# A change to a kernel

A Trainium2 kernel in Tile. Each change is traced through the code before it is run; then its result is given, and at the end why.

## The inputs

From the reference program:

~~~python
D_MODEL = 1024
BATCH = 1
SEQ = 256
DEPTH = 2
N_MIXERS = 2
N_MLA_LAYERS = (DEPTH + 1) // 2
N_SB_LAYERS = DEPTH // 2
BLOCK_Q = 128
EPS = 1e-6
MLA_HEADS = 8
MLA_Q_LORA = 384
MLA_KV_LORA = 256
MLA_NOPE = 128
MLA_ROPE = 64
MLA_V = 128
ROPE_THETA = 10000.0
POS_OFFSET_MAX = 4096
SB_HEADS = 8
SB_HEAD_DIM = D_MODEL // SB_HEADS
MEM_LEN = 256
MEM_HEADS = 4
MEM_HEAD_DIM = 128
D_FF = 4 * D_MODEL
NEG_BIG = -1e30
N_A_LAYERS = DEPTH // 2
N_B_LAYERS = DEPTH - N_A_LAYERS
ALPHA = (2.0 * DEPTH) ** 0.25
BETA = (8.0 * DEPTH) ** -0.25
LN_EPS = 1e-5
NEG_INF = -1e30
RET_HEADS = 4
RET_QK_DIM = D_MODEL // RET_HEADS
RET_V_DIM = 2 * D_MODEL // RET_HEADS
RET_CHUNK = 128
RET_IN = 2 * RET_HEADS * RET_QK_DIM + 2 * RET_HEADS * RET_V_DIM
NSA_HEADS = 16
NSA_GROUPS = 4
NSA_REP = NSA_HEADS // NSA_GROUPS
NSA_HEAD_DIM = D_MODEL // NSA_HEADS
N_BRANCH = 3
CMP_STRIDE = 16
CMP_LEN = 2 * CMP_STRIDE
CMP_HIDDEN = 256
SLC_BLOCK = 64
SLC_TOPK = 16
WINDOW = 512
Q_BLOCK = 128
def setup_inputs(seed=0):
    out = dict(first_inputs(seed))
    for name, value in second_inputs(seed + 1).items():
        if name != "x":
            out[name + "_2"] = value
    return out
def setup_inputs(seed=0):
    import zlib
    import numpy as np
    out = dict(_drawn_inputs(seed))
    spreads = {}
    factors = {'norm_mix': 3.725,
     'norm_cross': 8.0,
     'norm_mem': 7.554,
     'mla_g_q': 8.0,
     'mla_g_kv': 5.909,
     'ada_b_2': 3.32,
     'kv_ada_b_2': 29.213,
     'cmp_pe_2': 8.0,
     'cmp_b1_2': 62.566}
    for name, (base, spread) in spreads.items():
        noise = np.random.default_rng([zlib.crc32(name.encode()), seed]).standard_normal(out[name].shape)
        drawn = base * np.exp(spread * noise) if base else spread * noise
        out[name] = jnp.asarray(drawn.astype(out[name].dtype))
    for name, factor in factors.items():
        out[name] = (out[name] * factor).astype(out[name].dtype)
    return out
~~~

## The kernel

This version passes the check below. Parts that the changes do not touch are left out, as marked.

~~~python
import math
from contextlib import ExitStack
import numpy as np
import concourse.bass as bass
from concourse import mybir
F32 = mybir.dt.float32
F32R = mybir.dt.float32r
F16 = mybir.dt.float16
I32 = mybir.dt.int32
U32 = mybir.dt.uint32
AF = mybir.ActivationFunctionType
ALU = mybir.AluOpType
AX = mybir.AxisListType
PSUM = bass.MemoryType.PSUM
P = 128
S = 256
D = 1024
KT = D // P
# ... lines 19 to 36 left out
STAGES = ("mla", "cross0", "mlp0", "sb", "cross1", "mlp1", "final", "ret", "peer0", "nsa", "peer1")
# ... lines 38 to 44 left out
def _grans(blocks):
    n, p, c = blocks.shape
    per = 1024 // c
    g = -(-n // per)
    if g * per != n:
        blocks = np.concatenate([blocks, np.zeros((g * per - n, p, c), blocks.dtype)], axis=0)
    return np.ascontiguousarray(blocks.reshape(g, per, p, c).transpose(0, 2, 1, 3).reshape(g, p, 1024))
# ... lines 52 to 82 left out
    cols, arrs, at = {}, [], 0
# ... lines 84 to 114 left out
def _vectors(a):
# ... lines 116 to 125 left out
    at = 0
# ... lines 127 to 129 left out
    return np.ascontiguousarray(np.concatenate([v for _, v in parts], axis=1))
def pack(a):
# ... lines 132 to 190 left out
    for i in range(2):
# ... lines 192 to 195 left out
        o[f"peer_u{i}"] = np.ascontiguousarray(u.transpose(1, 3, 2, 0).reshape(NK, P, D))
# ... lines 197 to 200 left out
class Stream:
    def __init__(self, k, plan):
        self.k = k
        self.grans = [g for _, gs in plan for g in gs]
        self.names = [name for name, gs in plan for _ in gs]
# ... lines 206 to 210 left out
        self.at = 0
# ... lines 212 to 222 left out
    def _conv(self):
# ... lines 224 to 226 left out
        h = k.stream.tile([P, 1024], F32R, name="wh", bufs=CONV_BUFS)
        l = k.stream.tile([P, 1024], F32R, name="wl", bufs=CONV_BUFS)
# ... lines 229 to 247 left out
    def block(self, name, cols):
        if self.col + cols > 1024:
            self.skip()
        if self.col == 0:
            self.conv.pop(self.at - 1, None)
            self.k.tick()
            self.ahead()
            self.k.run_posts()
        assert self.names[self.at] == name, (self.names[self.at], name)
        h, l = self.conv[self.at]
        c = self.col
        self.col += cols
        if self.col == 1024:
            self.col = 0
            self.at += 1
        return h[:, c:c + cols], l[:, c:c + cols]
# ... lines 264 to 267 left out
class TileSum:
    def __init__(self, k, ps, n, lag=2):
        self.k, self.ps, self.n, self.lag = k, ps, n, lag
    def square(self, i, src):
        sq = self.k.act.tile([P, S], F32, name="sq", bufs=SQ_BUFS)
        self.k.nc.scalar.activation(sq, src, AF.Square)
        self.add(i, sq)
    def add(self, i, x):
        k = self.k
        if i == 0:
            self.acc = x
        elif i < self.n - 1:
            prev = self.acc
            if i == 1:
                self.acc = k.act.tile([P, S], F32, name="acc", bufs=2)
            k.nc.gpsimd.tensor_tensor(self.acc, prev, x, op=ALU.add)
        if i == self.n - 2 and self.ps is not None:
            k.later(self.total, self.lag)
        if i == self.n - 1:
            self.x = x
            if self.ps is not None:
                k.later(self.last)
# ... lines 290 to 293 left out
class Kern:
# ... lines 295 to 311 left out
        self.nc.scalar.preload_act_table_set("natural_log_exp_and_others")
    def post(self, f):
        self.posts.append(f)
    def run_posts(self):
        p, self.posts = self.posts, []
        for f in p:
            f()
    def later(self, f, tiles=1):
        self.defer.append([tiles, f])
    def due(self, cap=3):
        for d in self.defer:
            d[0] -= 1
        run = []
        while self.defer and self.defer[0][0] <= 0 and len(run) < cap:
            run.append(self.defer.pop(0)[1])
        return run
    def flush(self):
        d, self.defer = self.defer, []
        for _, f in d:
            f()
    def c(self, name):
        a, b = self.ccols[name]
        return self.const[:, a:b]
    def v(self, name, i):
        a, b = VEC[name]
        assert a + i < b
        return self.vec[:, a + i:a + i + 1]
    def mm3(self, ps, wh, wl, xh, xl, start, stop):
        mm = self.nc.tensor.matmul
# ... lines 341 to 346 stand in the diff
            t = psum.tile([P, 2, S], F32, name=tag)
            banks.append(t)
        mm = self.nc.tensor.matmul
        done = 0
        if self.ws.at == 0:
            self.ws._conv()
            self.ws.rest()
        for i in range(kt):
            d = self.due(2)
            self.run_posts()
            while pre and done < min(i + look, kt):
                pre(done)
                done += 1
                if self.ws.at == 0 and done == 2:
                    self.ws._conv()
                    self.ws.rest()
            self.run_posts()
            for n in range(GROUP):
                wh, wl = self.ws.block(name, P)
                o = banks[n // 2][:, n % 2, :]
                kw = dict(skip_group_check=True)
                mm(o, wh, xh[:, i, :], start=i == 0 and n % 2 == 0, stop=False, **kw)
                mm(o, wh, xl[:, i, :], start=False, stop=False, **kw)
                mm(o, wl, xh[:, i, :], start=False, stop=i == kt - 1, **kw)
            for f in d:
                f()
            if hook:
                hook(i)
        for n in range(GROUP):
            evac(n, banks[n // 2][:, n % 2, :])
    def lin_t(self, name, xh, xl, kt, nt, evac, psum=None, tag="lin", first=0):
        self.run_posts()
        for n in range(first, nt):
            ps = (psum or self.ps).tile([P, S], F32, name=tag)
            d = self.due()
            for i in range(kt):
                wh, wl = self.ws.block(name, P)
                self.mm3(ps, wh, wl, xh[:, i, :], xl[:, i, :], i == 0, i == kt - 1)
# ... lines 385 to 387 left out
    def lin_v(self, name, xh, xl, kt, cg, evac):
        mm = self.nc.tensor.matmul
        self.run_posts()
        for g in range(cg):
# ... lines 392 to 396 left out
            for i in range(kt):
                wh, wl = self.ws.block(name, 512)
                for b in range(2):
                    t = slice(b * P, (b + 1) * P)
                    mm(pt[b], xh[:, i, t], wh, start=i == 0, stop=False)
                    mm(pt[b], xl[:, i, t], wh, start=False, stop=False)
                    mm(pt[b], xh[:, i, t], wl, start=False, stop=i == kt - 1)
# ... lines 404 to 407 left out
    def split(self, h, l, src, scale=None):
        vec = self.nc.vector
        self.run_posts()
        if scale is None:
            self.nc.scalar.activation(h, src, AF.Copy)
            self.post(lambda: vec.tensor_tensor(l, src, h.bitcast(F32), op=ALU.subtract))
        else:
            self.nc.scalar.activation(h, src, AF.Copy, scale=scale)
            self.post(lambda: vec.scalar_tensor_tensor(l, src, scale, h.bitcast(F32), op0=ALU.mult, op1=ALU.subtract))
    def rstd(self, ps, n, eps, pool, name, width=S, out=None):
        nc = self.nc
        v = pool.tile([P, width], F32, name="meanc", bufs=1)
        nc.vector.tensor_scalar(v, ps, 1.0 / n, eps, op0=ALU.mult, op1=ALU.add)
        return self.rstd_of(v, pool, name, width, out)
    def rstd_of(self, v, pool, name, width=S, out=None, tmp=None):
# ... lines 423 to 433 left out
        nc.vector.scalar_tensor_tensor(r, t, 1.5, y, op0=ALU.add, op1=ALU.mult)
# ... lines 435 to 449 left out
    def early_load(self, u):
        x = lambda c0, c1: self.nc.sync.dma_start(self.X[:, c0:c1, :], self.a["xT"][:, c0:c1, :])
# ... lines 452 to 472 left out
    def open_ps(self, turns=True):
        self.turns = turns
        es = ExitStack()
        self.ps = es.enter_context(self.tc.tile_pool(name="ps", bufs=3, space=PSUM, reuse_waits="tile"))
        return es
    def rope_table(self, room):
# ... lines 479 to 484 left out
        c1 = 6.28125
        rest = TWO_PI - c1
# ... lines 487 to 491 left out
        v.tensor_scalar(t, ang, 1.0 / TWO_PI, pht, op0=ALU.mult, op1=ALU.add)
        v.tensor_scalar(t, t, 12582912.0, None, op0=ALU.add)
        yield
        self.mem_load()
        v.tensor_scalar(t, t, -12582912.0, None, op0=ALU.add)
        for cst in (c1, c2, c3):
            v.scalar_tensor_tensor(ang, t, -cst, ang, op0=ALU.mult, op1=ALU.add)
        nc.sync.dma_start(self.const, self.a["consts"])
        yield
        v.tensor_scalar(ang, ang, ph, None, op0=ALU.add)
# ... lines 502 to 511 left out
        nc.scalar.activation(e, self.crow, AF.Exp, scale=-1.0)
        yield
        nc.scalar.activation(e, e, AF.Ln, bias=1.0)
        yield
        nc.scalar.activation(e, e, AF.Exp, scale=-1.0)
        nc.vector.tensor_tensor(self.crow, self.crow, e, op=ALU.mult)
    def ada_gen(self):
        nc, pool = self.nc, self.adap
        yield from self.silu_c()
        yield
        crow = self.crow
        tiles = {}
        for j in range(112 + 2):
            if j < 112:
                t = pool.tile([P, D], F32, name="adaw", bufs=3)
                nc.sync.dma_start(t, self.a["ada"][j])
                tiles[j] = t
            if j >= 2:
                t = tiles.pop(j - 2)
                nc.vector.tensor_tensor_reduce(out=t, in0=t, in1=crow, scale=1.0, scalar=0.0,
                                               op0=ALU.mult, op1=ALU.add, accum_out=self.mod[:, j - 2:j - 1])
            yield
            if j % 4:
                yield
        a, b = VEC["ada_b"][0], VEC["kv_ada_b"][1]
        nc.vector.tensor_tensor(self.mod, self.mod, self.vec[:, a:b], op=ALU.add)
        for c0 in (8, 32, 48 + 8, 48 + 32, 96 + 8):
            nc.vector.tensor_scalar(self.mod[:, c0:c0 + 8], self.mod[:, c0:c0 + 8], 1.0, None, op0=ALU.add)
    def norm_begin(self, gname, gi, kts=KT, tag="x", pool=None, bank="sum"):
# ... lines 541 to 548 stand in the diff
        return st
    def norm_tile(self, st, n, src):
        st["sum"].square(n, src)
        if st["g"]:
            self.split(st["h"][:, n, :], st["l"][:, n, :], src, self.v(st["g"], st["gi"] + n))
    def norm_finish(self, st, n, name, out=None, flush=True):
        if flush:
            self.flush()
        return self.rstd(st["ps"], n, EPS, self.act, name, out=out)
    def resid(self, name, oh, ol, kt, nxt, scale=None, pre=None):
        nc = self.nc
        def evac(n, ps):
            x = self.X[:, n, :]
            if scale is None:
                nc.vector.tensor_tensor(x, ps, x, op=ALU.add)
            else:
                t = self.act.tile([P, S], F32, name="modt", bufs=2)
                nc.vector.tensor_tensor(t, ps, scale, op=ALU.mult)
                nc.vector.tensor_tensor(x, t, x, op=ALU.add)
            if nxt is not None:
                self.norm_tile(nxt, n, x)
        if pre:
            self.lin_head(name, oh, ol, kt, evac, self.ps, "lin", pre=pre, look=1)
        self.lin_t(name, oh, ol, kt, KT, evac, first=GROUP if pre else 0)
    def late(self, st, n, name, flush=True):
        box = {}
        def get():
            if "r" not in box:
                box["r"] = self.norm_finish(st, n, name, flush=flush)
            return box["r"]
        return get
    def soft_causal(self, ps, scale, pool, sb=3):
# ... lines 581 to 585 left out
        for i, sl in enumerate((slice(0, P), slice(P, 384))):
            nc.vector.tensor_tensor_reduce(out=s[:, sl], in0=ps[:, sl], in1=cm[:, sl], scale=1.0, scalar=-3e38,
                                           op0=ALU.add, op1=ALU.max, accum_out=mx[:, i:i + 1])
# ... lines 589 to 602 left out
    def transp(self, s, n, pool, name="pT", tb=2):
# ... lines 604 to 608 left out
        nc.scalar.copy(r, pt[:, :n * P])
        return r
    def out_bank(self):
        self.run_posts()
# ... lines 613 to 615 left out
        mm = self.nc.tensor.matmul
# ... lines 617 to 650 left out
    def mla(self):
        nc, tc, ps = self.nc, self.tc, self.ps
        st = self.norm_begin("norm_mix", 0, bank="s")
        rs = self.late(st, D, "rs", flush=False)
        with tc.tile_pool(name="mla", bufs=1, reuse_waits="tile") as mp:
# ... lines 656 to 664 left out
            def evac(n, p):
# ... lines 666 to 671 left out
                else:
                    nc.scalar.copy(kpe, p)
            def lat_norms(n):
                if n == 4:
                    self.run_posts()
# ... lines 677 to 683 left out
                    nc.vector.tensor_scalar(v, v, EPS, None, op0=ALU.add)
# ... lines 685 to 695 left out
            def evac_v(g, b, p):
                if g == 0 and b == 0:
                    pk = self.bank("o", [P, S])
                    nc.tensor.matmul(pk, self.c("dup"), kpe, start=True, stop=True)
                    nc.scalar.copy(krot, pk)
# ... lines 701 to 725 left out
            pipe = self.Pipe([lambda h, _: scores(*h), lambda h, s: self.soft_norm(*s), lambda h, s: tr(h, s),
                              lambda h, t: out(h[0], t)], (1, 1, 1))
            for h in range(H_MLA):
                dst = []
                for j in range(3):
                    t = mp.tile([P, S], F32, name=f"qk{j}", bufs=2)
                    dst.append(t)
                def evac_q(n, p):
                    nc.vector.tensor_tensor(dst[n], p, (rq, rqcs)[n], op=ALU.mult)
                def evac_k(n, p):
                    nc.vector.tensor_tensor(dst[2], p, rr["k"], op=ALU.mult)
                self.lin_t("mla_heads", cq["h"], cq["l"], 3, 2, evac_q)
                self.lin_t("mla_heads", ckv["h"], ckv["l"], 2, 1, evac_k)
                self.later(lambda h=h, dst=dst: pipe.push((h, dst)), 2)
            self.flush()
            self.iota_table()
            self.bg.append(pipe.gen())
            self.mem_v(0)
            pipe.drain()
            self.nxt = self.norm_begin("norm_cross", 0)
            self.resid("mla_o", oh, ol, KT, self.nxt)
    def mem_load(self):
        self.memn = self.mempool.tile([P, KT, S], F32, name="memn")
        self.nc.sync.dma_start(self.memn, self.a["memT"])
    def mem_k(self, i, hook=None):
        nc = self.nc
        mp = self.mempool
        mk = self.memkv.tile([P, 4, S], F32, name="memk", bufs=2)
        if i == 0:
# ... lines 755 to 761 stand in the diff
            if i == 0:
                self.norm_tile(st, n, self.memn[:, n, :])
            else:
                self.split(st["h"][:, n, :], st["l"][:, n, :], self.memn[:, n, :], self.v("norm_mem", i * KT + n))
        def evac_k(n, p):
            nc.scalar.copy(mk[:, n, :], p)
        self.lin_head(f"xa_k{i}", st["h"], st["l"], KT, evac_k, self.ps, "lin", pre=pre, hook=hook)
        if self.mem_r is None:
            self.mem_r = self.norm_finish(st, D, "memr", self.mempool)
            self.mem_col = self.mempool.tile([P, 2], F32, name="memcol")
        for n in range(4):
            nc.gpsimd.tensor_tensor(mk[:, n, :], mk[:, n, :], self.mem_r, op=ALU.mult)
    def cols(self, r, dst):
        pt = self.bank("t", [P, 512])
        for j in range(2):
            self.nc.tensor.transpose(pt[:, j * P:(j + 1) * P], r[:, j * P:(j + 1) * P], self.ident)
        self.nc.vector.tensor_copy(dst, pt.rearrange("p (j k) -> p j k", k=P)[:, :2, 0])
    def mem_v(self, i):
        mv = self.memkv.tile([P, 2, 512], F32, name="memv", bufs=2)
        self.mv = getattr(self, "mv", []) + [mv]
        def evac_v(g, b, p):
            self.nc.scalar.activation(mv[:, b, :], p, AF.Copy, scale=self.mem_col[:, b:b + 1])
        self.lin_v(f"xa_v{i}", self.mst[i]["h"], self.mst[i]["l"], KT, 1, evac_v)
    def cross(self, i):
        nc, tc = self.nc, self.tc
        st = self.nxt
        rs = self.late(st, D, "rs")
        mm = nc.tensor.matmul
        scale = P ** -0.5
        with tc.tile_pool(name="cross", bufs=1, reuse_waits="tile") as mp:
# ... lines 792 to 811 left out
            def tr(h, s):
# ... lines 813 to 818 left out
                nc.scalar.copy(r, pt)
# ... lines 820 to 825 left out
            pipe = self.Pipe([lambda h, _: scores(*h), lambda h, s: norm(*s), lambda h, s: tr(h, s),
# ... lines 827 to 840 left out
    def mlp(self, i):
        nc, tc = self.nc, self.tc
        st = self.nxt
        rs = self.late(st, D, "rs")
        with tc.tile_pool(name="mlp", bufs=1, reuse_waits="tile") as mp:
# ... lines 846 to 864 left out
    def sb(self):
        nc, tc = self.nc, self.tc
        st = self.nxt
        rs = self.late(st, D, "rs")
        mm = nc.tensor.matmul
        scale = P ** -0.5
        with tc.tile_pool(name="sb", bufs=1, reuse_waits="tile") as mp:
# ... lines 872 to 882 left out
            def scores(h, qk):
# ... lines 884 to 894 left out
                nc.vector.scalar_tensor_tensor(sp, z, 0.0, e, op0=ALU.max, op1=ALU.add)
                for c0 in (0, 256):
                    nc.gpsimd.affine_select(sp[:, c0:c0 + P], sp[:, c0:c0 + P], pattern=[[1, P]],
# ... lines 898 to 907 left out
            def weights(z, p):
                nc.vector.tensor_tensor(z, z, p[:, :384], op=ALU.subtract)
                for c0 in (0, 256):
                    nc.gpsimd.affine_select(z[:, c0:c0 + P], z[:, c0:c0 + P], pattern=[[1, P]],
                                            compare_op=ALU.is_gt, fill=NEG, base=0, channel_multiplier=-1)
                nc.scalar.activation(z, z, AF.Exp)
                return z
            def out(h, a):
                c = slice(h * P, (h + 1) * P)
                o = self.pv(a, V[:, 0, c], V[:, 1, c])
                self.split(oh[:, h, :], ol[:, h, :], o)
            pipe = self.Pipe([lambda h, _: scores(*h), lambda h, s: sums(h, s), lambda h, t: weights(*t),
                              lambda h, t: out(h[0], t)], (2, 1, 2))
            for h in range(8):
                dst = []
                for j in range(2):
                    t = mp.tile([P, S], F32, name=f"qk{j}", bufs=2)
                    dst.append(t)
                def evac(n, p):
                    nc.vector.tensor_tensor(dst[n], p, box["r"], op=ALU.mult)
                    self.later(pipe.run if n == 0 else lambda h=h, dst=dst: pipe.push((h, dst)))
                self.lin_t("sb_qk", st["h"], st["l"], KT, 2, evac)
            self.flush()
            self.nxt = self.norm_begin("norm_cross", KT)
            self.resid("sb_o", oh, ol, KT, self.nxt, pre=pipe.pre(1, lambda e: e[0]))
    def modcol(self, base, n):
        return self.mod[:, base + n:base + n + 1]
    def modulate(self, h, l, src, sc, sh, n, eng=None):
        t = self.act.tile([P, S], F32, name="modt", bufs=2)
        (eng or self.nc.vector).tensor_scalar(t, src, self.modcol(sc, n), self.modcol(sh, n), op0=ALU.mult, op1=ALU.add)
        self.split(h, l, t)
    def final(self):
        nc = self.nc
# ... lines 941 to 949 stand in the diff
    def scale_x(self):
        for n in range(KT):
            x = self.X[:, n, :]
            self.nc.gpsimd.tensor_scalar(x, x, ALPHA, None, op0=ALU.mult)
# ... lines 954 to 960 stand in the diff
            cos, sin = tab[:, 0:S], tab[:, S:2 * S]
            V = mp.tile([P, 2, 2048], F32, name="V")
            gate = mp.tile([P, 16, S], F32, name="gate")
            yh = mp.tile([P, 16, S], F32R, name="yh")
            yl = mp.tile([P, 16, S], F32R, name="yl")
            def evac_v(g, b, p):
                m = mp.tile([P, 1], F32, name="vm", bufs=4)
                v = V[:, b, g * 512:(g + 1) * 512]
                nc.scalar.activation(v, p, AF.Copy, accum_out=m)
                nc.vector.tensor_scalar(m, m, 1.0 / RET_DV, None, op0=ALU.mult)
                nc.vector.tensor_scalar(v, v, m, None, op0=ALU.subtract)
            self.lin_v("ret_v", xh, xl, KT, 4, evac_v)
            self.lin_t("ret_g", xh, xl, KT, 16, lambda n, p: nc.scalar.activation(gate[:, n, :], p, AF.Silu))
            self.logexp()
            def scores(h, qk):
                q, k = qk
                p = self.bank("s", [P, 512])
                for j in range(2):
                    mm(p[:, 0:256], k[:, j, 0:P], q[:, j, :], start=j == 0, stop=j == 1)
                for j in range(2):
                    mm(p[:, 256:384], k[:, j, P:], q[:, j, P:], start=j == 0, stop=j == 1)
                a = mp.tile([P, 384], F32, name="a", bufs=2)
                nc.vector.tensor_tensor(a, p[:, :384], tab[:, 512 + h * 384:512 + (h + 1) * 384], op=ALU.mult)
                return a
            def out(h, a):
                sums = TileSum(self, None, 4)
                for d in range(4):
                    c = slice(h * 512 + d * P, h * 512 + (d + 1) * P)
                    o = self.pv(a, V[:, 0, c], V[:, 1, c])
# ... lines 990 to 1001 left out
            pipe = self.Pipe([lambda h, _: scores(*h), lambda h, s: out(h[0], s), lambda h, t: norm(h[0], t)], (1, 2))
            ready = []
            for h in range(RET_H):
# ... lines 1005 to 1007 left out
                def evac(n, p):
                    self.later(ready.pop() if n == 0 and ready else pipe.run)
                    nc.scalar.copy(raw[:, n, :], p)
                    if n % 2 == 0:
                        return
                    dst = (q, k)[n // 2]
# ... lines 1014 to 1016 left out
                    nc.vector.tensor_mul(dst[:, 0, :], x1, cos)
                    eng = nc.gpsimd if n == 1 else nc.vector
                    eng.tensor_mul(t1, x2, sin)
                    nc.vector.tensor_mul(dst[:, 1, :], x1, sin)
                    eng.tensor_mul(t2, x2, cos)
                    nc.vector.tensor_tensor(dst[:, 0, :], dst[:, 0, :], t1, op=ALU.subtract)
                    nc.vector.tensor_tensor(dst[:, 1, :], dst[:, 1, :], t2, op=ALU.add)
                self.lin_t("ret_qk", xh, xl, KT, 4, evac)
# ... lines 1025 to 1027 left out
    def ln_cols(self):
        nc = self.nc
        t = self.cp.tile([P, 9, KT], F32, name="lnab")
        self.lnab = {"final": (t[:, 8, :], self.mod[:, 0:KT])}
# ... lines 1032 to 1034 left out
        for j, (c, sc, sh) in enumerate(((0, 32, 24), (1, 104, 96), (1, 56, 48), (2, 80, 72))):
# ... lines 1036 to 1039 left out
            nc.vector.tensor_tensor(t[:, 2 * j + 1, :], t[:, 2 * j + 1, :], self.mod[:, sh:sh + KT], op=ALU.add)
            self.lnab[sc, sh] = t[:, 2 * j, :], t[:, 2 * j + 1, :]
        ab = self.cp.tile([P, 2, 3 * KT], F32, name="lnx")
        for i, c0 in enumerate((g0, b0)):
            nc.vector.tensor_scalar(ab[:, i, :], self.vec[:, c0:c0 + 3 * KT], ALPHA, None, op0=ALU.mult)
# ... lines 1045 to 1047 left out
    def ln_in(self, n, ps, layer, which):
        x = self.X[:, n, :]
        self.nc.vector.scalar_tensor_tensor(x, ps, self.modcol(layer * 48 + which * 24 + 16, n), x,
                                            op0=ALU.mult, op1=ALU.add)
        self.ln_s.add(n, x)
        self.ln_q.square(n, x)
    def ln_stats(self):
# ... lines 1055 to 1063 left out
        nc.vector.tensor_scalar(m2, m2, 0.0, LN_EPS, op0=ALU.max, op1=ALU.add)
        self.ln_r = self.rstd_of(m2, self.act, "rs")
    def ln_resid(self, name, yh, yl, kt, layer, which, pre=None):
        self.ln_begin(self.bank("sum", [P, S]), self.bank("s", [P, S]))
        evac = lambda n, p: self.ln_in(n, p, layer, which)
        self.lin_head(name, yh, yl, kt, evac, self.ps, "lin", pre=pre, look=1)
        self.lin_t(name, yh, yl, kt, KT, evac, first=GROUP)
# ... lines 1071 to 1074 left out
    def ln_map(self, n, h, l, ab):
# ... lines 1076 to 1079 left out
        nc.scalar.activation(h[:, n, :], x, AF.Identity, scale=a, bias=b)
        def rest():
            nc.vector.tensor_scalar(t, x, a, b, op0=ALU.mult, op1=ALU.add)
            nc.vector.tensor_tensor(l[:, n, :], t, h[:, n, :].bitcast(F32), op=ALU.subtract)
        self.post(rest)
    def ln_maps(self, *dst):
        for i, (h, l, ab) in enumerate(dst):
            for n in range(KT):
                if i == 0:
                    self.ln_tile(n)
                self.run_posts()
                self.ln_map(n, h, l, ab)
        self.run_posts()
    def ln_x(self, n, c):
        x = self.X[:, n, :]
        i = c * KT + n
        self.nc.gpsimd.tensor_scalar(x, x, self.lnx[:, 0, i:i + 1], self.lnx[:, 1, i:i + 1], op0=ALU.mult, op1=ALU.add)
    def ln_store(self, c, store):
        nc = self.nc
        for n in range(KT):
            x = self.X[:, n, :]
            self.ln_tile(n)
            if n % 2:
                nc.scalar.activation(x, x, AF.Identity, scale=self.v("ln_g", c * KT + n), bias=self.v("ln_b", c * KT + n))
            else:
                nc.vector.tensor_scalar(x, x, self.v("ln_g", c * KT + n), self.v("ln_b", c * KT + n),
                                        op0=ALU.mult, op1=ALU.add)
            store(n)
    def peer(self, layer):
# ... lines 1109 to 1116 stand in the diff
        self.ps_es.close()
        gp = es.enter_context(tc.tile_pool(name="peerg", bufs=1, reuse_waits="tile"))
        G0 = gp.tile([P, PART, S], F32, name="G0")
        rt = es.enter_context(tc.tile_pool(name="route", bufs=1, reuse_waits="tile"))
        i1T = rt.tile([P, S], F16, name="i1T")
        i2T = rt.tile([P, S], F16, name="i2T")
        wT = rt.tile([P, 2, S], F16, name="wT")
        pu = es.enter_context(tc.tile_pool(name="pu", bufs=2, space=PSUM, reuse_waits="tile"))
        pw = es.enter_context(tc.tile_pool(name="pw", bufs=2, space=PSUM, reuse_waits="tile"))
        iota = self.c("iota")
        tk = ExitStack()
        tp = tk.enter_context(tc.tile_pool(name="topk", bufs=1, reuse_waits="tile"))
        pe = tk.enter_context(tc.tile_pool(name="pe", bufs=2, space=PSUM, reuse_waits="tile"))
        keys = tp.tile([P, 16, NK], F32, name="keys")
        nc.scalar.dma_start(keys, self.a[f"peer_k{layer}"])
        sv, si = [], []
        for b in range(2):
            t = tp.tile([P, 16, TOPK], F32, name=f"sv{b}")
            sv.append(t)
            t = tp.tile([P, 16, TOPK], U32, name=f"si{b}")
            si.append(t)
        work = []
        def top16(vals, idx, src):
            nc.vector.max(vals[:, 0:8], src)
            nc.vector.max_index(idx[:, 0:8], vals[:, 0:8], src)
            nc.vector.match_replace(src, vals[:, 0:8], src, -3e38)
            nc.vector.max(vals[:, 8:16], src)
            nc.vector.max_index(idx[:, 8:16], vals[:, 8:16], src)
        spt = {}
        def evac_q(n, p):
            q = tp.tile([P, S], F32, name="q", bufs=2)
            nc.scalar.copy(q, p)
            def score():
# ... lines 1150 to 1156 left out
                if n % 4 == 3:
                    for b in range(2):
                        s = tp.tile([P, 4, NK], F32, name=f"sc{b}", bufs=3)
                        nc.scalar.copy(s.rearrange("p a b -> p (a b)"), spt[b])
# ... lines 1161 to 1170 left out
        def route():
            done = 0
            while done < 32:
                n = 2 if self.ws.next_conv % SHARE == 0 else 1
# ... lines 1175 to 1183 left out
            for b in range(2):
                s2 = sv[b].rearrange("p (h c) k -> p h c k", c=2)
                nc.vector.tensor_copy(sif[b], si[b])
                for hs in (slice(0, 4), slice(4, 8)):
                    nc.gpsimd.tensor_tensor(comb[b][:, hs], s2[:, hs, 0, :].unsqueeze(3).to_broadcast([P, 4, TOPK, TOPK]),
                                            s2[:, hs, 1, :].unsqueeze(2).to_broadcast([P, 4, TOPK, TOPK]), op=ALU.add)
# ... lines 1190 to 1200 left out
            for j in range(2):
# ... lines 1202 to 1215 left out
                for b in range(2):
                    nc.vector.tensor_reduce(ix[j][b], ohf[b], axis=AX.X, op=ALU.add)
# ... lines 1218 to 1222 left out
            yield
            for b in range(2):
                nc.scalar.activation(w[b], w[b], AF.Exp)
            yield
            for b in range(2):
                nc.vector.tensor_reduce(sm[b], w[b], axis=AX.X, op=ALU.add)
                nc.vector.reciprocal(sm[b], sm[b])
                nc.vector.tensor_tensor(w[b], w[b], sm[b].unsqueeze(2).to_broadcast([P, 8, TOPK]), op=ALU.mult)
            yield
            yield
            pt = []
            for b in range(2):
                t = pw.tile([P, 512], F32, name="w")
                pt.append(t)
                for i, src in enumerate((ix[0][b], ix[1][b], w[b].rearrange("p h k -> p (h k)"))):
                    nc.tensor.transpose(t[:, i * P:(i + 1) * P], src, self.ident)
            yield
            for b in range(2):
                cols = slice(b * P, (b + 1) * P)
                t = pt[b]
                nc.scalar.copy(i1T[:, cols], t[:, 0:P])
                nc.scalar.copy(i2T[:, cols], t[:, P:2 * P])
                ws = tp.tile([P, P], F32, name="wscaled", bufs=1)
                nc.scalar.activation(ws, t[:, 2 * P:3 * P], AF.Copy, scale=W_SCALE)
                nc.scalar.copy(wT[:, 0, cols], ws)
                nc.vector.tensor_tensor(wT[:, 1, cols], ws, wT[:, 0, cols], op=ALU.subtract)
            yield
        self.bg.append(route())
        share, self.pool_share = self.pool_share, SHARE
# ... lines 1252 to 1268 stand in the diff
            live = {}
            def build(i):
                ts = slice(i * TB, (i + 1) * TB)
                A = ab.tile([P, P, TB], F16, name="A", bufs=2)
                E = ab.tile([P, PART, TB], F16, name="E", bufs=1)
                nc.vector.tensor_tensor(E, self.iota8[:, part * PART:(part + 1) * PART, :],
                                        i2T[:, ts].unsqueeze(1).to_broadcast([P, PART, TB]), op=ALU.is_equal)
                nc.vector.tensor_tensor(A, self.iota8, i1T[:, ts].unsqueeze(1).to_broadcast([P, P, TB]), op=ALU.is_equal)
                B = ab.tile([P, 2, PART, TB], F16, name="B", bufs=2)
                for j in range(2):
                    nc.vector.tensor_tensor(B[:, j], E, wT[:, j, ts].unsqueeze(1).to_broadcast([P, PART, TB]), op=ALU.mult)
                live[i] = A, B
            def product(i):
                A, B = live.pop(i)
                pt = pw.tile([P, TB, PART], F32, name="w")
                for t in range(TB):
                    for j in range(2):
                        mm(pt[:, t, :], A[:, :, t], B[:, j, :, t], start=j == 0, stop=j == 1)
                live[i] = pt
            def scale(i):
                pc = live.pop(i).rearrange("p t c -> p c t")
                for (G, m, c0) in segs:
                    g = G[:, 0:m, i * TB:(i + 1) * TB]
                    nc.vector.scalar_tensor_tensor(g, pc[:, c0:c0 + m, :], 1.0 / W_SCALE, g, op0=ALU.mult, op1=ALU.mult)
            for i in range(n + 2):
                if i >= 1 and i - 1 < n:
                    product(i - 1)
                if i >= 2:
                    scale(i - 2)
# ... lines 1298 to 1300 left out
        u_chunks(0, PART, G0)
# ... lines 1302 to 1310 left out
        def v_chunks(G, n, first, last):
# ... lines 1312 to 1319 left out
            for c in range(0, n, 2):
                gh, gl = sp.pop(c)
                for j in range(2):
                    wh, wl = self.ws.block(f"peer_v{layer}", D)
                    if j == 0:
                        prep(c + 2)
                    for d in range(KT):
# ... lines 1327 to 1330 left out
                        mm(o, wh[:, ds], gh[:, j, :], start=fst and d % 2 == 0, stop=False, skip_group_check=True)
                        mm(o, wh[:, ds], gl[:, j, :], start=False, stop=False, skip_group_check=True)
                        mm(o, wl[:, ds], gh[:, j, :], start=False, stop=lst, skip_group_check=True)
        LATE = PART - EARLY
        self.pool_share = 1
        self.bg.append(w_gen(0, [(G0, PART, 0)], ab))
        u_chunks(PART, PART + EARLY, G1)
        self.drain_bg()
        self.pool_share = share
        v_chunks(G0, LATE, True, False)
        u_chunks(PART + EARLY, 2 * PART, G0)
        self.pool_share = 1
        self.bg.append(w_gen(1, [(G1, EARLY, 0), (G0, LATE, EARLY)], ab))
        v_chunks(G0[:, LATE:, :], EARLY, False, False)
        self.drain_bg()
        self.pool_share = share
        self.logexp()
        v_chunks(G1, EARLY, False, False)
        v_chunks(G0, LATE, False, True)
        pss = []
        for j in range(2):
            t = pw.tile([P, S], F32, name="w")
            pss.append(t)
        self.ln_begin(*pss)
        for n in range(KT):
            self.ln_in(n, vo[n // 2][:, n % 2, :], layer, 1)
        self.ln_stats()
        es.close()
    def nsa(self):
        nc, tc = self.nc, self.tc
        mm = nc.tensor.matmul
        with ExitStack() as es:
# ... lines 1363 to 1375 stand in the diff
            Z = []
            for c in range(2):
                z = mp.tile([P, NSA_G, CMP_N, 16], F32, name=f"Z{c}")
                Z.append(z)
            kT = mp.tile([P, 2, 2, 2, S], F32, name="kT")
            nc.gpsimd.memset(kT, 0.0)
            vp = mp.tile([P, 2, 2, NSA_G, P], F32, name="vp")
            nc.gpsimd.memset(vp, 0.0)
            hid = mp.tile([P, 2, 2, NSA_G, CMP_N], F32, name="hid")
            kc = mp.tile([P, 2, 2, CMP_N], F32, name="kc")
            nc.gpsimd.memset(kc, 0.0)
            vc = mp.tile([CMP_N, NSA_G, P], F32, name="vc")
            nc.gpsimd.memset(vc, 0.0)
            gates = mp.tile([P, 2, 48], F32, name="gates")
            pe0 = VEC["cmp_pe"][0]
            def windows(src, lo, par):
                base = src[lo:lo + 64, par:par + 1]
                return bass.AP(tensor=base.tensor, offset=base.offset, ap=[list(base.ap[0]), [16, CMP_N], [2, 16]])
            def zbuild(c, p, swapped):
                for e in range(2):
                    for par in range(2):
                        src = nat[:, c * 2 + p, :] if e == par else swapped
                        lo = par * 64
                        pe = self.vec[lo:lo + 64, pe0 + c * 16:pe0 + c * 16 + 16]
                        nc.vector.tensor_tensor(Z[c][lo:lo + 64, 2 * p + e], windows(src, lo, par),
                                                pe.unsqueeze(1).to_broadcast([64, CMP_N, 16]), op=ALU.add)
            def evac_k(n, p):
                if n < 4:
                    nc.scalar.copy(nat[:, n, :], p)
# ... lines 1405 to 1409 left out
                else:
                    for e in range(2):
                        r = slice(e * 64, (e + 1) * 64)
                        nc.scalar.copy(kT[r, (n - 4) // 2, n % 2, e, :], p[r])
            self.lin_head("nsa_k", kh, kl, KT, evac_k, self.ps, "lin")
            self.lin_t("nsa_k", kh, kl, KT, 8, evac_k, first=GROUP)
            def evac_v(g, b, p):
                pr = p.rearrange("p (b g f) -> p b g f", b=2, g=NSA_G)
                for e in range(2):
                    nc.scalar.copy(vp[:, b, :, e::2, e * 64:(e + 1) * 64], pr[:, :, e::2, :])
            self.lin_v("nsa_v", kh, kl, KT, 1, evac_v)
            pg = self.ps.tile([P, 2, 256], F32, name="lin")
            for i in range(KT):
                wh, wl = self.ws.block("nsa_gate", P)
                for b in range(2):
                    t = slice(b * P, (b + 1) * P)
                    kw = dict(skip_group_check=True)
                    mm(pg[:, b, :48], h1[0][:, i, t], wh[:, :48], start=i == 0 and b == 0, stop=False, **kw)
                    mm(pg[:, b, :48], h1[1][:, i, t], wh[:, :48], start=False, stop=False, **kw)
                    mm(pg[:, b, :48], h1[0][:, i, t], wl[:, :48], start=False, stop=i == KT - 1, **kw)
            nc.scalar.activation(gates, pg[:, :, :48], AF.Sigmoid)
            for c in range(2):
                for ht in range(2):
# ... lines 1433 to 1435 left out
                    nc.scalar.activation(hid[:, c, ht].rearrange("p g n -> p (g n)"), p, AF.Gelu_apprx_tanh,
# ... lines 1437 to 1448 left out
            oh = mp.tile([P, KT, S], F32R, name="kh")
            ol = mp.tile([P, KT, S], F32R, name="kl")
# ... lines 1451 to 1455 left out
            def cmp_soft(j, q):
# ... lines 1457 to 1464 left out
                for e in range(2):
                    nc.vector.tensor_tensor(s[:, e], ps[:, e, :, :CMP_N], cneg, op=ALU.add)
# ... lines 1467 to 1471 left out
                nc.vector.tensor_reduce(mx, sf, axis=AX.X, op=ALU.add)
# ... lines 1473 to 1486 left out
            def cmp_tr(s):
# ... lines 1488 to 1492 left out
                nc.scalar.copy(pT, pt)
# ... lines 1494 to 1507 left out
            def s0(it, _):
# ... lines 1509 to 1534 left out
            self.lin_t("nsa_q", h1[0], h1[1], KT, 8, evac_q)
            self.flush()
            self.ln_resid("nsa_o", oh, ol, KT, 1, 0, pre=pipe.pre(1, lambda e: e[1]))
def plan_of(stages, a):
    def wt(name):
        return name, [a[name][g] for g in range(a[name].shape[0])]
    def chunks(name, c0, c1):
        return name, [a[name][c] for c in range(c0, c1)]
    def vchunks(name, c0, c1):
        return name, [a[name][:, c, :] for c in range(c0, c1)]
    def peer(i):
        u, v = f"peer_u{i}", f"peer_v{i}"
# ... lines 1547 to 1549 left out
    per = {
# ... lines 1551 to 1556 left out
        "final": [],
# ... lines 1558 to 1562 left out
    return [x for s in stages for x in per[s]]
def body(tc, aps, out, stages=STAGES):
    nc = tc.nc
    with ExitStack() as ctx:
# ... lines 1567 to 1569 left out
        k.ws = Stream(k, plan_of(stages, aps))
# ... lines 1571 to 1577 left out
            k.mempool = mem.enter_context(tc.tile_pool(name="mem", bufs=1))
            k.pos = k.mempool.tile([P, S], I32, name="pos")
        k.ws.start()
        if "mla" not in stages:
            k.iota_table()
            k.logexp()
            k.bg.append(k.ada_gen())
        for s in stages:
            if s == "mla":
                k.mla()
            elif s == "sb":
                if s == stages[0]:
                    k.nxt = k.norm_begin("norm_mix", KT)
                    for n in range(KT):
                        k.norm_tile(k.nxt, n, k.X[:, n, :])
                        k.flush()
                k.sb()
            elif s[:5] == "cross":
                k.cross(int(s[5]))
                mem.close()
            elif s[:3] == "mlp":
                k.mlp(int(s[3]))
            elif s == "final":
                k.drain_bg()
                k.ln_cols()
                b1.close()
                k.final()
            elif s == "ret":
                if s == stages[0]:
# ... lines 1607 to 1614 stand in the diff
                k.ret()
            elif s[:4] == "peer":
                k.peer(int(s[4]))
                k.ps_es = k.open_ps(turns=False)
            elif s == "nsa":
                k.nsa()
        last = stages[-1]
        store = lambda n: nc.sync.dma_start(out[:, n, :], k.X[:, n, :])
        norms = {"ret": 0, "peer0": 1, "nsa": 2, "peer1": 3}
        if last in norms:
            k.ln_store(norms[last], store)
        else:
            for n in range(KT):
                store(n)
            k.flush()
            k.drain_bg()
            mem.close()
            if last not in ("final",):
                b1.close()
        k.ps_es.close()
def kernel(**inputs):
    import concourse.bacc as bacc
    import concourse.tile as tile
    from concourse.bass_utils import run_bass_kernel_spmd
    arrays = pack({n: np.asarray(v) for n, v in inputs.items()})
    nc = bacc.Bacc("TRN2", target_bir_lowering=False, num_devices=1)
    aps = {n: nc.dram_tensor("in_" + n, v.shape, mybir.dt.from_np(v.dtype), kind="ExternalInput").ap()
           for n, v in arrays.items()}
    out = nc.dram_tensor("out", (P, KT, S), F32, kind="ExternalOutput").ap()
# ... lines 1644 to 1648 left out
~~~

## The check

Each version is built for the chip and then run in the instruction-level simulator with its race detector on. The run must end, and the outputs must be finite and agree with the reference within bounds. A version can fail by a data race, a semaphore race, a deadlock, NaN or inf, wrong values, a read of memory that it has not written, or a refusal by the build. The simulator fills memory that was never written with NaN and refuses most reads of bytes that still belong to an earlier tile. Tile gives a tile its slot at its first write; tiles of one tag take their slots in the order in which the code first writes them, while other ready work may be reordered; a deadlock over slots is found when the kernel is built. The race detector takes semaphore waits and drains, with what follows from them, as order. Queue order serves between TensorE's matmuls and transposes, except in the row-tile case below; on another engine it does not order a compute instruction's write after an earlier compute instruction's read, whatever the distance. It also counts as data races, when nothing orders them, two engines on one PSUM bank and 32-partition quadrant, reads included; two matmuls from different row tiles of one tiling mode into one bank and quadrant; and two Pool instructions in which different Q7 cores both read or both write the same 16 partitions, the cores being counted from each operand's start partition. A wait on an engine's compute instruction covers its earlier compute instructions. Most reads of SBUF or PSUM bytes last written under another tensor's name are refused, padding included.

## Change 1, to the kernel above

~~~diff
--- before.py
+++ after.py
@@ -341,6 +341,9 @@
         mm(ps, wh, xh, start=start, stop=False)
         mm(ps, wh, xl, start=False, stop=False)
         mm(ps, wl, xh, start=False, stop=stop)
+    def pair(self, pool, name, kts=KT):
+        t = pool.tile([P, kts, 2, S], F32R, name=name, bufs=1)
+        return t[:, :, 0, :], t[:, :, 1, :], t
     def lin_head(self, name, xh, xl, kt, evac, psum, tag, pre=None, look=5, hook=None):
         banks = []
         for j in range(GROUP // 2):
@@ -541,8 +544,7 @@
         st = {}
         pool = pool or self.act
         if gname:
-            st["h"] = pool.tile([P, kts, S], F32R, name=tag + "h", bufs=1)
-            st["l"] = pool.tile([P, kts, S], F32R, name=tag + "l", bufs=1)
+            st["h"], st["l"], st["hl"] = self.pair(pool, tag, kts)
         st["ps"] = self.bank(bank, [P, S])
         st["g"], st["gi"], st["kts"] = gname, gi, kts
         st["sum"] = TileSum(self, st["ps"], kts)
@@ -755,7 +757,8 @@
             st = self.norm_begin("norm_mem", 0, pool=mp, tag="m", bank="s")
             self.mk, self.mst, self.mem_r = [mk], [st], None
         else:
-            st = {"h": mp.tile([P, KT, S], F32R, name="mh", bufs=1), "l": mp.tile([P, KT, S], F32R, name="ml", bufs=1)}
+            st = {}
+            st["h"], st["l"], st["hl"] = self.pair(mp, "m")
             self.mk.append(mk)
             self.mst.append(st)
         def pre(n):
@@ -941,9 +944,9 @@
         st = self.nxt
         self.run_posts()
         r = self.norm_finish(st, D, "rs")
-        self.h1 = self.act.tile([P, KT, S], F32R, name="xh", bufs=1), self.act.tile([P, KT, S], F32R, name="xl", bufs=1)
+        self.h1 = self.pair(self.act, "x")
         self.ln_r = r
-        self.ln_maps((*self.h1, self.lnab["final"]))
+        self.ln_maps((*self.h1[:2], self.lnab["final"]))
         for n in range(KT):
             x = self.X[:, n, :]
             nc.gpsimd.tensor_scalar(x, x, self.v("norm_final", n), ALPHA, op0=ALU.mult, op1=ALU.mult)
@@ -954,7 +957,7 @@
     def ret(self):
         nc, tc = self.nc, self.tc
         mm = nc.tensor.matmul
-        xh, xl = self.h1
+        xh, xl, _ = self.h1
         with tc.tile_pool(name="ret", bufs=1, reuse_waits="tile") as mp:
             tab = mp.tile([P, 2048], F32, name="tab")
             nc.sync.dma_start(tab, self.a["ret_tab"])
@@ -1109,8 +1112,7 @@
         nc, tc = self.nc, self.tc
         mm = nc.tensor.matmul
         es = ExitStack()
-        hh = self.act.tile([P, KT, S], F32R, name="xh", bufs=1)
-        hl = self.act.tile([P, KT, S], F32R, name="xl", bufs=1)
+        hh, hl, hx = self.pair(self.act, "x")
         self.ln_maps((hh, hl, self.lnab[layer * 48 + 32, layer * 48 + 24]))
         for n in range(KT):
             self.ln_x(n, 2 * layer)
@@ -1252,17 +1254,19 @@
         self.lin_head(f"peer_q{layer}", hh, hl, KT, evac_q, pw, "w")
         self.lin_t(f"peer_q{layer}", hh, hl, KT, 16, evac_q, psum=pu, tag="u", first=GROUP)
         self.flush()
-        def u_chunks(c0, c1, dst, per=None):
-            for c in range(c0, c1, 2):
-                p = pu.tile([P, 512], F32, name="u")
-                for j in range(2):
-                    o = p[:, j * S:(j + 1) * S]
-                    for i in range(KT):
-                        wh, wl = self.ws.block(f"peer_u{layer}", P)
-                        self.mm3(o, wh, wl, hh[:, i, :], hl[:, i, :], i == 0, i == KT - 1)
-                    if per:
-                        per()
-                nc.scalar.activation(dst[:, c - c0:c - c0 + 2, :].rearrange("p a b -> p (a b)"), p, AF.Gelu_apprx_tanh)
+        def u_chunks(c0, c1, dst):
+            for c in range(c0, c1):
+                p = pu.tile([P, 2, S], F32, name="u")
+                g = dst[:, c - c0, :]
+                for i in range(KT):
+                    wh, wl = self.ws.block(f"peer_u{layer}", P)
+                    mm(p, wh, hx[:, i], start=i == 0, stop=False, skip_group_check=True)
+                    mm(p[:, 0, :], wl, hh[:, i, :], start=False, stop=i == KT - 1, skip_group_check=True)
+                nc.vector.tensor_tensor(g, p[:, 0, :], p[:, 1, :], op=ALU.add)
+                if c % 2:
+                    g2 = dst[:, c - c0 - 1:c - c0 + 1, :]
+                    self.post(lambda g2=g2: nc.scalar.activation(g2, g2, AF.Gelu_apprx_tanh))
+            self.run_posts()
         def w_gen(part, segs, ab):
             TB = 8
             n = S // TB
@@ -1363,13 +1367,13 @@
             mp = es.enter_context(tc.tile_pool(name="nsa", bufs=1, reuse_waits="tile"))
             kh = mp.tile([P, KT, S], F32R, name="kh")
             kl = mp.tile([P, KT, S], F32R, name="kl")
-            h1 = self.act.tile([P, KT, S], F32R, name="xh", bufs=1), self.act.tile([P, KT, S], F32R, name="xl", bufs=1)
+            h1 = self.pair(self.act, "x")
             w1 = mp.tile([P, 2, 16, 256], F32, name="w1")
             for i in range(2):
                 nc.sync.dma_start(w1[:, i], self.a["cmp_w1"][i].rearrange("p (l f) -> p l f", l=16))
             w2 = mp.tile([P, 2, 192], F32, name="w2")
             nc.scalar.dma_start(w2, self.a["cmp_w2"].rearrange("p (t f) -> p t f", t=2))
-            self.ln_maps((kh, kl, self.lnab[104, 96]), (*h1, self.lnab[56, 48]))
+            self.ln_maps((kh, kl, self.lnab[104, 96]), (*h1[:2], self.lnab[56, 48]))
             for n in range(KT):
                 self.ln_x(n, 1)
             nat = mp.tile([P, 4, S], F32, name="nat")
@@ -1607,8 +1611,7 @@
                     k.drain_bg()
                     b1.close()
                     k.ln_cols()
-                    k.h1 = (k.act.tile([P, KT, S], F32R, name="xh", bufs=1),
-                            k.act.tile([P, KT, S], F32R, name="xl", bufs=1))
+                    k.h1 = k.pair(k.act, "x")
                     for n in range(KT):
                         k.modulate(k.h1[0][:, n, :], k.h1[1][:, n, :], k.X[:, n, :], 8, 0, n)
                     k.scale_x()
~~~

### Trace

1. The hunks, in order.
   - `pair` is new: one tile `[P, kts, 2, S]` F32R, bufs=1, returned as an h view, an l view and the whole tile.
   - `norm_begin` takes `st["h"]`, `st["l"]`, `st["hl"]` from `pair`; in the printed calls the tag becomes "x" or "m" instead of "xh"/"xl" or "mh"/"ml".
   - `mem_k` for i != 0 does the same with tag "m".
   - `final`, `ret`, `nsa` and the `ret`-first branch of `body` hold `h1` as a triple; `ln_maps` gets `h1[:2]`.
   - `peer` gets `hh, hl, hx` from tag "x".
   - `u_chunks` now takes one chunk per PSUM tile, tag "u", `[P, 2, S]` F32. It issues two matmuls per k-tile instead of three, adds the two halves on VectorE into `dst`, and runs Gelu in place over two chunks through `post`.

2. Space. The old tiles cost 8·256·4 = 8192 bytes each per partition, 16384 for both. The new tile is 8·2·256·4 = 16384 bytes in one slot, so the sum is unchanged.

3. Do the views keep their shapes? `t[:, :, 0, :]` is `[P, 8, 256]`, so `h[:, n, :]` and `xh[:, i, t]` index as before, with a row step of 512 elements. Partitions still come from dim 0, and the innermost run is contiguous. `split` writes `h[:, n, :]`, and `h.bitcast(F32)` keeps the element size. Consumers of the triple: `xh, xl, _ = self.h1` in `ret`, `h1[0]`/`h1[1]` in `nsa`, `k.h1[0]`/`k.h1[1]` in `body`. Each unpacks correctly.

4. Could merging two tags into one close a slot cycle? A new "x" tile gets its slot at its first write, the h write of tile 0. That now waits for readers of both old halves. In the linear layers those readers come in groups (`mm(o, wh, xh…)`, `mm(o, wh, xl…)`, `mm(o, wl, xh…)`), all issued before the evacuations that start the next norm. For "m", the i = 0 readers are `xa_k0` and `mem_v(0)`; the h half alone already had to wait for both. No printed line reads an old l half after a new h write. Whether another tile in `act` is named "x" cannot be settled, since parts are left out.

5. The matmuls of `u_chunks`, for c = 0. `p` is 2·256·4 = 2048 bytes, exactly one bank. At i = 0, `mm(p, wh, hx[:, i], start=True)` has a moving operand of `[128, 2, 256]`, 512 columns, which is the limit. It clears the bank's bits and writes both halves: columns 0–255 get wh·h and 256–511 get wh·l. Then `mm(p[:, 0, :], wl, hh[:, 0, :], start=False)` adds wl·h to the first half, whose bits are set. At i = 4 both accumulate. At i = 7 the second matmul carries stop=True. The sum of the halves is wh·h + wh·l + wl·h, the same three terms as `mm3`.

6. Is the missing stop on columns 256–511 a fault? The only stop names `p[:, 0, :]`. The Trainium skill's PSUM page says `last_mm` behaves as 0x0 and has no observable effect, and `skip_group_check=True` is given on both matmuls. The stored sums are complete by then, so the values do not depend on it.

7. Weight order. The old loop drew `block(f"peer_u{layer}", P)` for c, j, i with c stepping by 2; the new one draws for c, i with c stepping by 1. Both give KT blocks per chunk in the same order, so the assert on names holds. The dropped `per` argument is passed by none of the printed calls.

8. The evacuation: `nc.vector.tensor_tensor(g, p[:, 0, :], p[:, 1, :], op=ALU.add)`. Where do its operands lie? `g = dst[:, c - c0, :]` is SBUF (G0 or G1). `p` comes from `pu`, opened with `space=PSUM`. Both tensor inputs are therefore in PSUM, in one bank. The skill's PSUM page allows a VectorE instruction at most one tensor input from PSUM; given two, the chip reads the second as zeros and reports no error. The exceptions are pointer scalars and the match-value pairs; a `[P, 256]` stream is neither. The operand is illegal on every chunk of both peer layers, from the first call `u_chunks(0, PART, G0)`.

9. Does an existing line form the same thing? The printed VectorE two-tensor instructions on PSUM pair it with SBUF, for example `tensor_tensor(x, ps, x)`, `tensor_tensor(t, ps, scale)`, and `scalar_tensor_tensor(g, pc…, g)` in `scale`. None shows a second PSUM input, so the form is new among the printed lines.

10. What would follow if it were built? By the page, `p[:, 1, :]` reads as zero, so wh·l is lost from every pre-Gelu score while wl·h stays. The hidden values would then carry only the rounded high part of the activations, finite but less exact. Whether that exceeds the bound cannot be computed here. The check counts an operand that hardware rules do not allow as a build refusal, and the rule can be decided from the operands' memory spaces alone, so refusal would come first.

11. The deferred Gelu. For odd c, `g2 = dst[:, c - c0 - 1:c - c0 + 1, :]` covers the two rows just written; `g2=g2` binds at definition, and the trailing `self.run_posts()` emits the last one before `w_gen` or `v_chunks` over those rows is appended. The old step of 2 likewise wrote chunks in pairs. The values of PART and EARLY are in left-out lines; with even bounds every row is activated once. Dependencies on `dst` are tracked from both engines' accesses, so the in-place Gelu is ordered after the adds.

12. Bank sharing. `pu` has two slots; chunk c+2 reuses chunk c's bank after its add. The only reader of `p` is VectorE, and TensorE writing the other slot touches another bank.

13. Weighing. The re-layout, the 512-column matmul and the deferred Gelu hold in the printed lines. The certain fault is the VectorE add with both inputs in PSUM. The likeliest outcome is a refusal by the build for an illegal operand pair. Wrong values from a zeroed second input come next; a pass remains only if neither the build nor the simulator applies the rule, or the lost term is within bounds.

Verdict before the run: the build refuses it (chance of passing: 21 in 100).

### Result

The version was refused by the build.

~~~text
AssertionError: tensor_tensor: in0 and in1 cannot both be in PSUM; an instruction reads at most one non-scalar input from PSUM (copy one to SBUF first)
  line 1648, in kernel: body(tc, aps, out)
  line 1620, in body: k.peer(int(s[4]))
  line 1305, in peer: u_chunks(0, PART, G0)
  line 1265, in u_chunks: nc.vector.tensor_tensor(g, p[:, 0, :], p[:, 1, :], op=ALU.add)
~~~

## Trying a fix

Step 8 found this fault. The message's in0 and in1 are `p[:, 0, :]` and `p[:, 1, :]` at line 1265, reached from `u_chunks(0, PART, G0)` at line 1305. One half must pass through SBUF first; `g` can hold it, and no other printed VectorE line needs this.

~~~diff
--- before.py
+++ after.py
@@ -1263,5 +1263,6 @@
                     mm(p, wh, hx[:, i], start=i == 0, stop=False, skip_group_check=True)
                     mm(p[:, 0, :], wl, hh[:, i, :], start=False, stop=i == KT - 1, skip_group_check=True)
-                nc.vector.tensor_tensor(g, p[:, 0, :], p[:, 1, :], op=ALU.add)
+                nc.scalar.copy(g, p[:, 1, :])
+                nc.vector.tensor_tensor(g, p[:, 0, :], g, op=ALU.add)
                 if c % 2:
                     g2 = dst[:, c - c0 - 1:c - c0 + 1, :]
~~~

The add now has one PSUM and one SBUF input, the form `resid` uses. The copy puts wh·l into `g`, and Tile orders copy, add and Gelu through `g`, so the two engines do not read the bank together. No tile or byte is added. What remains is a second fault that the refusal hid, in the merged x slot, the interleaved views or the 512-column matmul; odd PART or EARLY is unlikely. A pass is likely. Chance of passing: 86 in 100.

The patched version passed the check.

The run confirms the cause: with the half in `p[:, 1, :]` passed through SBUF, the check passes, though the patched version was not run on a chip. The patch cures the fault and keeps the whole change; it costs one ScalarE copy per chunk, for which the add waits. No run tested `pair` or the 512-column matmul alone. The forecast's even PART and EARLY rest on left-out lines, and the pass does not print them.

## Why change 1 failed

A VectorE instruction may take at most one tensor input from PSUM; the Trainium skill's PSUM page states the limit, and the message gives the same rule. Neither half is a `[P, 1]` scalar, so the exception for pointer scalars does not apply.

The old lines were protected because `mm3` accumulated all three products into one region, so no add was needed after the matmuls, and ScalarE's Gelu alone read the bank.

On a chip. The build refuses this version, so no program exists and nothing reaches a chip.

The trace in hindsight. Step 8 decided it, by tracing `p` to a PSUM pool and applying the one-input rule to both operands. The counts hold on recount: 16384 bytes for the merged tile, 2048 bytes for `p`, 512 moving columns. Step 10 expected the refusal to come first, though the check's text lists only a refusal by the build and does not state the rule on operands that the step ascribes to it. Step 13 still allowed for a run with wrong values or a pass; the message settles that the build refuses. The patched version keeps `pair`, the 512-column matmul and the stop on one half only, and its pass agrees with steps 3, 5 and 6. Steps 4 and 11 rested in part on left-out lines (other tiles of `act`, the values of PART and EARLY).

To carry over. Check the memory space of every tensor input of a VectorE instruction: at most one may lie in PSUM, where pointer scalars and the inputs of the match-value pairs do not count. A matmul result split over two PSUM regions can be summed by VectorE once one part is in SBUF, or accumulated into one region by the matmuls themselves.
